# A change to a kernel

A Trainium2 kernel in raw Bass. Each change is traced through the code before it is run; then its result is given, and at the end why.

## The inputs

From the reference program:

~~~python
D_MODEL = 1024
BATCH = 1
SEQ = 512
DEPTH = 1
DEC_BATCH = 1
DEC_SEQ = 256
PAST_LEN = 128
HEAD_DIM = 64
H_DIFF = 4
H_DIL = 4
DIL_CONFIGS = ((128, 1), (512, 4), (2048, 16))
N_DIL = len(DIL_CONFIGS)
N_ATTN_HEADS = H_DIFF + N_DIL * H_DIL
DIFF_QK = H_DIFF * 2 * HEAD_DIM
DIFF_V = H_DIFF * 2 * HEAD_DIM
DIL_W = N_DIL * H_DIL * HEAD_DIM
N_BRANCH = 2
W_IN_COLS = 2 * DIFF_QK + DIFF_V + 3 * DIL_W + N_BRANCH * D_MODEL
SPLITS = (DIFF_QK, 2 * DIFF_QK, 2 * DIFF_QK + DIFF_V,
          2 * DIFF_QK + DIFF_V + DIL_W, 2 * DIFF_QK + DIFF_V + 2 * DIL_W,
          2 * DIFF_QK + DIFF_V + 3 * DIL_W)
Q_BLOCK = 128
N_BUCKETS = 32
MAX_DISTANCE = 128
N_GROUPS = 4
E_PER_GROUP = 4
N_EXPERTS = N_GROUPS * E_PER_GROUP
TOP_K = 2
D_EXPERT = 256
EPS = 1e-6
NEG_INF = -1e30
kernel_name = "hybrid_diff_dilated_hmoe_encoder"
_drawn_inputs = setup_inputs
def setup_inputs(seed: int = 0) -> dict:
    key = jax.random.key(seed)
    ks = jax.random.split(key, 24)
    f32 = jnp.float32
    def nrm(k, shape, scale):
        return jax.random.normal(k, shape, f32) * scale
    def gain(k, shape):
        return 1.0 + 0.02 * jax.random.normal(k, shape, f32)
    return {
        "x_prompt": nrm(ks[0], (BATCH, SEQ, D_MODEL), 1.0),
        "x_sample": nrm(ks[1], (DEC_BATCH, DEC_SEQ, D_MODEL), 1.0),
        "rel_bias": nrm(ks[2], (N_BUCKETS, N_ATTN_HEADS), 0.1),
        "norm_mix": gain(ks[3], (DEPTH, D_MODEL)),
        "w_in": nrm(ks[4], (DEPTH, D_MODEL, W_IN_COLS), D_MODEL ** -0.5),
        "lam_q1": nrm(ks[5], (DEPTH, HEAD_DIM), 0.1),
        "lam_k1": nrm(ks[6], (DEPTH, HEAD_DIM), 0.1),
        "lam_q2": nrm(ks[7], (DEPTH, HEAD_DIM), 0.1),
        "lam_k2": nrm(ks[8], (DEPTH, HEAD_DIM), 0.1),
        "subln_g": gain(ks[9], (DEPTH, 2 * HEAD_DIM)),
        "w_branch_a": nrm(ks[10], (DEPTH, DIFF_V, D_MODEL), DIFF_V ** -0.5),
        "w_branch_b": nrm(ks[11], (DEPTH, H_DIL * HEAD_DIM, D_MODEL), (H_DIL * HEAD_DIM) ** -0.5),
        "w_out": nrm(ks[12], (DEPTH, D_MODEL, D_MODEL), D_MODEL ** -0.5),
        "norm_ffn": gain(ks[13], (DEPTH, D_MODEL)),
        "w_group": nrm(ks[14], (DEPTH, D_MODEL, N_GROUPS), D_MODEL ** -0.5),
        "w_router": nrm(ks[15], (DEPTH, N_GROUPS, D_MODEL, E_PER_GROUP), D_MODEL ** -0.5),
        "w_exp_gate": nrm(ks[16], (DEPTH, N_EXPERTS, D_MODEL, D_EXPERT), D_MODEL ** -0.5),
        "w_exp_up": nrm(ks[17], (DEPTH, N_EXPERTS, D_MODEL, D_EXPERT), D_MODEL ** -0.5),
        "w_exp_down": nrm(ks[18], (DEPTH, N_EXPERTS, D_EXPERT, D_MODEL), D_EXPERT ** -0.5),
        "norm_final": gain(ks[19], (D_MODEL,)),
    }
def setup_inputs(seed=0):
    import zlib
    import numpy as np
    out = dict(_drawn_inputs(seed))
    spreads = {}
    factors = {'lam_q1': 44.997, 'subln_g': 2.839, 'norm_final': 8.054, 'norm_ffn': 2.809}
    for name, (base, spread) in spreads.items():
        noise = np.random.default_rng([zlib.crc32(name.encode()), seed]).standard_normal(out[name].shape)
        drawn = base * np.exp(spread * noise) if base else spread * noise
        out[name] = __import__('jax').numpy.asarray(drawn.astype(out[name].dtype))
    for name, factor in factors.items():
        out[name] = (out[name] * factor).astype(out[name].dtype)
    return out
~~~

## The kernel

This version passes the check below. Parts that the changes do not touch are left out, as marked.

~~~python
from contextlib import ExitStack
import concourse.bass as bass
from concourse import mybir
F32 = mybir.dt.float32
F32R = mybir.dt.float32r
U32 = mybir.dt.uint32
I32 = mybir.dt.int32
ACT = mybir.ActivationFunctionType
ALU = mybir.AluOpType
AX = mybir.AxisListType
P = 128
D = 1024
KD = D // P
S_PROMPT, S_SAMPLE = 512, 256
T = S_PROMPT + S_SAMPLE
NT = T // P
# ... lines 17 to 27 left out
N_GROUPS = 4
PER_GROUP = 4
E = N_GROUPS * PER_GROUP
DE = 256
OV_MAX = (2 * T - E) // P
TILES_MAX = E + OV_MAX
TILES_PAD = 32
SET = 3
SEGMENTS = E + SET
SEC_DIFF, SEC_SAMPLE_DIFF, SEC_NEAR, SEC_SAMPLE_NEAR = 0, 1024, 1536, 2560
SEC_D4, SEC_D16, SEC_SAMPLE_D4, SEC_SAMPLE_D16 = 3072, 3328, 3584, 3840
# ... lines 39 to 45 stand in the diff
    return block[:, P * (NT - 1 - t):P * (NT - t)]
def sequence(t):
    return (0, S_PROMPT) if t < TP else (S_PROMPT, S_SAMPLE)
# ... lines 49 to 62 left out
DIFF_K = [2, 3, 6, 7]
DIL_Q = [[8, 10, 0], [2, 4, 6]]
# ... lines 65 to 73 stand in the diff
    HALVES += [("k", DIFF_K[2 * pair]), ("k", DIFF_K[2 * pair + 1])]
for g in range(N_DIL):
# ... lines 76 to 126 left out
def build(nc, x_prompt, x_sample, rel_bias, norm_mix, w_in, lam_q1, lam_k1, lam_q2, lam_k2, subln_g,
          w_branch_a, w_branch_b, w_out, norm_ffn, w_group, w_router, w_exp_gate, w_exp_up,
          w_exp_down, norm_final, c_onehot, c_mats, c_small, y_prompt, y_sample):
# ... lines 130 to 137 stand in the diff
        def misc(name, shape, dt=F32):
            return ctx.enter_context(nc.sbuf_tensor(name, shape, dt))
# ... lines 140 to 152 left out
        def at(name, shape, dt, offset):
            return nc.alloc_sbuf_tensor_at(name, shape, dt, offset=base + offset)
        A_HT = 0
        A_W = A_HT + 2 * KD * T * 4
        A_BLK = A_W + 6 * 8192
        A_OA = A_BLK + 16 * T * 4
        A_OB = A_OA + H * T * 4
        A_ATT = A_OB + 2 * T * 4
# ... lines 161 to 166 left out
        ht_hi = at("ht_hi", [P, KD, T], F32R, A_HT)
        ht_lo = at("ht_lo", [P, KD, T], F32R, A_HT + KD * T * 4)
# ... lines 169 to 171 left out
        blk = at("blk", [P, 16, T], F32, A_BLK)
        v_diff = at("v_diff", [P, NT, 512], F32, A_BLK + 12 * T * 4)
        oa = at("oa", [P, H, T], F32, A_OA)
        ob = at("ob", [P, 2, T], F32, A_OB)
# ... lines 176 to 192 left out
        x1 = at("x1", [P, NT, D], F32, A_BLK)
        gain2 = at("gain2", [P, D], F32, A_BLK + 24576)
        h2 = at("h2", [P, 2, D], F32, A_BLK + 24576 + 4096)
        x1t_left = at("x1t_left", [P, NT, 4, P], F32, A_BLK + 24576 + 4096 + 8192)
        xg = at("xg", [P, 2, D], F32, A_BLK + 24576)
        xt_hi = at("xt_hi", [P, 2, KD, P], F32R, A_BLK + 24576 + 8192)
        xt_lo = at("xt_lo", [P, 2, KD, P], F32R, A_BLK + 24576 + 16384)
# ... lines 200 to 203 left out
        e_hi1 = at("e_hi1", [P, 3, 2048], F32R, A_HT)
        e_lo1 = at("e_lo1", [P, 3, 2048], F32R, A_HT + 24576)
# ... lines 206 to 209 left out
        e_raw = [at(f"e_raw{i}", [P, 3, 2048], F32, (A_OA, A_BLK)[i]) for i in range(2)]
        y_sb = at("y_sb", [P, 2, D], F32, A_OA + 24576)
        A_EH = A_OA + 24576 + 8192
        tanh_g = at("tanh_g", [P, 2, DE], F32, A_EH)
        he = at("he", [P, 2, DE], F32, A_EH + 2048)
        he_hi = at("he_hi", [P, 2, 2, P], F32R, A_EH + 4096)
        he_lo = at("he_lo", [P, 2, 2, P], F32R, A_EH + 6144)
        x1t_right = at("x1t_right", [P, 2, 4, P], F32, A_EH)
        A_R = A_EH + 8192
        w_rt = at("w_rt", [P, KD, 20], F32, A_R)
        mats = at("mats", [P, P], F32, A_R + 640)
        small = at("small", [P, C_END], F32, A_R + 1152)
        A_S = A_R + 1152 + 576
        lg = at("lg", [P, NT, 20], F32, A_S)
        gain_k = at("gain_k", [P, KD], F32, A_S + 480)
        r6 = at("r6", [P, 16, NT], F32, A_S + 512)
        r24 = at("r24", [P, 10, NT, 4], F32, A_S + 1024)
        r96 = at("r96", [P, 6, NT, E], F32, A_S + 2048)
        r16 = at("r16", [P, 8, SEGMENTS], F32, A_S + 5632)
        sel = at("sel", [P, NT, 4, 4], F32, A_S + 4928)
        over5 = at("over5", [P, E, 5], F32, A_S + 5312)
        ended = at("ended", [P, TILES_PAD, SEGMENTS], F32, A_BLK + 24576 + 21504)
        regs = at("regs", [P, 3, TILES_PAD], I32, A_S + 7936)
        slots_u = at("slots_u", [P, 3, 2, NT], U32, A_S + 8320)
        slots_f = at("slots_f", [P, 2, 2, NT], F32, A_S + 8480)
# ... lines 235 to 249 stand in the diff
        out_bank = [(work[0], 0), (work[0], 1), (main[0], 0), (main[0], 1), (main[1], 0), (main[1], 1)]
        s_const = sem("s_const")
# ... lines 252 to 254 left out
        s_gps = sem("s_gps")
# ... lines 256 to 311 left out
        s_tab = sem("s_tab")
# ... lines 313 to 324 left out
        s_he = sem("s_he")
        s_htr = sem("s_htr")
        s_hehi = sem("s_hehi")
# ... lines 328 to 343 stand in the diff
        s_out = sem("s_out")
        w_in_v = w_in[0].rearrange("(k p) n -> p k n", p=P)
# ... lines 346 to 348 left out
        gate_v = w_exp_gate[0].rearrange("e (k p) n -> e p k n", p=P)
        up_v = w_exp_up[0].rearrange("e (k p) n -> e p k n", p=P)
# ... lines 351 to 357 stand in the diff
            return xp_v[t] if t < TP else xs_v[t - TP]
        def out_rows(t):
# ... lines 360 to 364 left out
        def over(ap, shape, dim):
            return ap.unsqueeze(dim).broadcast_to(shape)
        def used(c):
# ... lines 368 to 373 left out
            hf, kh = divmod(c - CH_O, 2)
            return (s_wout, NT * (hf + 1)) if kh else (s_wused, hf + 1)
        def late(r, j, first):
            return not isinstance(r, int) or j >= first
        def is_new(eng, r, j):
            return eng.value_load(regs[0:1, 2, bass.ds(r * 2 + j, 1)], min_val=0, max_val=1)
        def loop_count(eng):
            eng.wait_ge(s_regs, 1)
            return eng.value_load(regs[0:1, 0, 0:1], min_val=(E // 2) - 2, max_val=(TILES_MAX // 2) - 2)
        block = ctx.enter_context(nc.Block())
        @block.sync
        def _(sp):
            def load_chunk(c):
# ... lines 387 to 400 left out
                else:
                    half, kh = divmod(c - CH_O, 2)
# ... lines 403 to 422 left out
            def load_expert(e, r, j, c):
                if late(r, j, 2):
                    sp.wait_ge(s_elo[c], r * 2 + (j - 1))
                    sp.nop()
                put = e8 if c < 2 else e2
                sp.dma_start(put(e_raw[j % 2][:, c, :]), expert_v[c][e]).then_inc(s_eraw[c][j % 2], 16)
            def load_tile(r, j, chunks):
                e = sp.value_load(regs[0:1, 1, bass.ds(r * 2 + j, 1)], min_val=0, max_val=E - 1)
# ... lines 431 to 433 left out
                        load_expert(e, r, j, c)
                with sp.If(new < 1):
# ... lines 436 to 453 stand in the diff
                sp.dma_start(h2_dram.ap()[P * t:P * t + P, :], h2[:, t % 2, :]).then_inc(s_h2out[t % 2], 16)
            def load_over_x1(c):
# ... lines 456 to 459 left out
            for t in range(NT):
                sp.wait_ge(s_x1, NT + t + 1)
                sp.dma_start(x1_dram.ap()[P * t:P * t + P, :], x1[:, t, :]).then_inc(s_x1out[t // 2], 16)
# ... lines 463 to 469 left out
            load_over_x1(2)
            for c in range(2):
# ... lines 472 to 502 stand in the diff
            sp.wait_ge(s_out, 16 * NT)
        @block.gpsimd
        def _(gp):
            gp.memset(ones[:, :], 1.0).then_inc(s_gps, 1)
            gp.memset(eps[:, :], EPS).then_inc(s_gps, 1)
            gp.wait_ge(s_gps, 2)
            gp.memset(table[32:33, :], NEG).then_inc(s_gps, 1)
            vec = vec_dram
            def load_bias(n):
# ... lines 512 to 519 left out
                gp.dma_start(b[:, 0:k * P].rearrange("p (r j) -> p r j", r=k),
                             bass.AP(vec, first, [[1, P], [256, k], [1, P]])).then_inc(done, 16)
                gp.dma_start(b[:, k * P:(2 * k - 1) * P].rearrange("p (r j) -> p r j", r=k - 1),
                             bass.AP(vec, first + 1, [[1, P], [256, k - 1], [1, P]])).then_inc(done, 16)
                if dil:
                    far = (8 + h) * VEC + (SEC_SAMPLE_D4 if short else SEC_D4)
                    at0 = (2 * k - 1) * P
                    gp.dma_start(b[:, at0:at0 + 2 * P].rearrange("p (g j) -> p g j", g=2),
                                 bass.AP(vec, far, [[1, P], [4 * VEC + 256, 2], [1, P]])).then_inc(done, 16)
            gp.wait_ge(s_vec_out, 16)
            for n in range(4 * H):
                load_bias(n)
            gp.wait_ge(s_mlo, KD // 2)
# ... lines 533 to 539 stand in the diff
            gp.dma_start(gain_k[:, :], norm_ffn.rearrange("o (k p) -> (o p) k", p=P), allow_slow_non_contiguous=True).then_inc(s_small, 16)
            gp.dma_start(mats[:, :], c_mats[1]).then_inc(s_small, 16)
            gp.dma_start(small[:, :], c_small).then_inc(s_small, 16)
# ... lines 543 to 545 left out
            gp.tensor_tensor(w_rt[:, :, :], w_rt[:, :, :], over(gain_k[:, :], [P, KD, 20], 2), ALU.mult).then_inc(s_wrt, 1)
            def gather(r, j):
                if late(r, j, 2):
                    gp.wait_ge(s_xtr, r * 2 + (j - 1))
                if isinstance(r, int):
                    ids = table_u[:, j:j + 1]
                else:
                    ids = column[:, j % 2:j % 2 + 1]
                    gp.tensor_copy(ids, table_u[:, bass.ds(r * 2 + j, 1)]).then_inc(s_column, 1)
                    gp.wait_ge(s_column, r * 2 + (j - 4))
# ... lines 556 to 561 stand in the diff
                    gp.wait_ge(s_elo[c], r * 2 + j)
                    gp.wait_ge(s_ehi[c], r * 2 + (j + 1))
# ... lines 564 to 570 left out
                with gp.If(new < 1):
                    gp.wait_ge(s_elo[c], r * 2 + j)
                    gp.wait_ge(s_ehi[c], r * 2 + (j + 1))
                    gp.tensor_tensor(lo.rearrange("p (a b) -> p a b", b=P),
                                     e_lo[1 - j % 2][c].rearrange("p (a b) -> p a b", b=P),
                                     over(ones[:, :], [P, 16, P], 1), ALU.mult).then_inc(s_elo[c], 1)
            gp.wait_ge(s_tab, 1)
            for done in s_h2out:
                gp.wait_ge(done, 16 * (NT // 2))
            for j in range(3):
# ... lines 581 to 604 stand in the diff
                dil, h, t = UNITS[u]
                if t or h % 2:
# ... lines 607 to 616 left out
            def main_item(kind, i):
# ... lines 618 to 621 left out
                return main[n % 2]
# ... lines 623 to 630 left out
            def vectors(i):
                ps = work_item("vec", i)
                if i == 0:
                    pe.wait_ge(s_onehot, 16 * 2)
                    pe.wait_ge(s_gps, 3)
# ... lines 636 to 776 left out
            def out_product(hf, kh, t, between=None):
# ... lines 778 to 781 left out
                if kh == 0 and hf == 0:
# ... lines 783 to 785 left out
                    else:
                        pe.wait_ge(s_main_v, 2 * KD - 1 + (ps is main[1]))
# ... lines 788 to 836 left out
            pe.matmul(main[1][:, 0:96], mats[:, :], a96, start=True, stop=True).then_inc(s_rank, 1)
# ... lines 838 to 843 left out
            gu_ps = lambda par: main[0][:, 512 * par:512 * par + 512]
            dn_ps = main[1]
            xt_ps = work[0]
            ht_ps = work[1][:, 0:DE]
            def turn_rows(r, j):
                pe.wait_ge(s_xg[j % 2], r * 16 + 16 * (j // 2 + 1))
                if late(r, j, 1):
                    pe.wait_ge(s_xtlo, r * 2 + j)
                for k in range(KD):
                    if k == 4 and not late(r, j, 1):
# ... lines 854 to 856 left out
            def gate_up(r, j):
                par = j % 2
                pe.wait_ge(s_xtlo, r * 2 + (j + 1))
                if late(r, j, 2):
                    pe.wait_ge(s_he, r * 4 + 2 * (j - 1))
                for c in range(2):
                    pe.wait_ge(s_elo[c], r * 2 + (j + 1))
                hi, lo = (w[par].rearrange("p c (k n) -> p k c n", k=KD) for w in (gate_up_hi, gate_up_lo))
                passes(gu_ps(par), [((xt_hi[:, par, k, :], xt_lo[:, par, k, :]), (hi[:, k, :, :], lo[:, k, :, :]))
                                    for k in range(KD)]).then_inc(s_gu, 1)
            def turn_hidden(r, j):
                pe.wait_ge(s_he, r * 4 + 2 * (j + 1))
                if late(r, j, 1):
                    pe.wait_ge(s_helo, r * 2 + j)
                for k in range(2):
                    last = pe.transpose(ht_ps[:, P * k:P * k + P], he[:, j % 2, P * k:P * k + P], ident[:, :])
                last.then_inc(s_htr, 1)
            def down(r, j):
                par = j % 2
                pe.wait_ge(s_helo, r * 2 + (j + 1))
                pe.wait_ge(s_elo[2], r * 2 + (j + 1))
                if late(r, j, 1):
                    pe.wait_ge(s_y, r * 2 + j)
                hi, lo = e2(e_hi[par][2]), e2(e_lo[par][2])
                for cc in range(2):
                    cols = slice(512 * cc, 512 * cc + 512)
# ... lines 883 to 891 stand in the diff
            turn_rows(0, 0)
            for j in range(3):
                tile(0, j)
            loops = loop_count(pe)
            with pe.Fori(0, loops) as r:
                tile(r, 3)
                tile(r, 4)
            tile(loops, 3)
            gate_up(loops, 4)
            down(loops, 3)
            turn_hidden(loops, 4)
            down(loops, 4)
        @block.scalar
        def _(act):
# ... lines 906 to 908 left out
            def split_hi(c):
# ... lines 910 to 912 left out
                act.activation(w_hi[:, c % 2, :], raw[:, c % 2, :], ACT.Copy).then_inc(s_whi, 1)
# ... lines 914 to 921 left out
            def turned_hi(t):
                ps = work_ready("xt", t)
                act.activation(ht_hi[:, :, P * t:P * t + P], ps[:, :].rearrange("p (k n) -> p k n", k=KD),
                               ACT.Copy).then_inc(s_xhi, 1)
# ... lines 926 to 933 left out
            def copy_vectors(i):
                ps = work_ready("vec", i)
                act.activation(vecs[:, 1024 * i:1024 * i + 1024], ps[0:16, :], ACT.Copy).then_inc(s_work_a, 1)
# ... lines 937 to 952 left out
            def empty_turn(u):
# ... lines 954 to 959 left out
                act.activation(prob_t[:, u % 2, 0:w], ps[:, 0:w], ACT.Copy).then_inc(s_work_a, 1)
            def empty_pv(u):
                dil, h, t = UNITS[u]
                ps = work_ready("pv", u)
                if not dil:
                    act.activation(oa[:, h, P * t:P * t + P][:, ::-1], ps[:, 0:P], ACT.Copy).then_inc(s_work_a, 1)
                    return
                act.activation(tile_columns(ob[:, h // 2, :], t)[:, ::-1], ps[:, 0:P], ACT.Copy).then_inc(s_work_a, 1)
            def empty_half(s):
# ... lines 969 to 971 left out
                if kind == "q":
                    act.activation(blk[:, HALVES[s][1], ::-1], ps[:, 0:T], ACT.Copy, scale=SCALE).then_inc(s_main_a, 1)
                elif kind == "k":
                    act.activation(blk[:, HALVES[s][1], :], ps[:, 0:T], ACT.Copy).then_inc(s_main_a, 1)
                elif kind == "gate":
                    act.activation(blk[:, HALVES[s][1], :], ps[:, 0:T], ACT.Tanh, scale=0.5).then_inc(s_main_a, 1)
                else:
# ... lines 979 to 982 left out
                    act.activation(dst, src, ACT.Copy).then_inc(s_main_a, 1)
            for s in range(N_SLOTS):
# ... lines 985 to 1010 left out
                if s == HEADS_DONE:
                    act.wait_ge(s_work_a, emptied(WORK, WORK_NO[("pv", len(UNITS) - 2)], WORK_BY_VECTOR)[1])
                    act.activation(ob_hi[:, :, :], ob[:, :, :], ACT.Copy).then_inc(s_ohi, 1)
                    act.wait_ge(s_oan, H)
                    act.activation(oa_hi[:, :, :], oa[:, :, :], ACT.Copy).then_inc(s_ohi, 1)
            split_hi(CH_A)
            for j in range(KD):
                act.wait_ge(s_merged, j + 1)
                act.activation(ht_hi[:, j, :], blk[:, GATE_A[j], :], ACT.Copy, scale=0.5).then_inc(s_mhi, 1)
# ... lines 1020 to 1026 left out
            def split_expert(r, j, chunks):
                par = j % 2
# ... lines 1029 to 1032 left out
                def split(c):
# ... lines 1034 to 1036 left out
                    act.wait_ge(s_eraw[c][par], r * 16 + 16 * (j // 2 + 1))
                    act.activation(e_hi[par][c], e_raw[par][:, c, :], ACT.Copy).then_inc(s_ehi[c], 1)
# ... lines 1039 to 1045 left out
                with act.If(new < 1):
                    for c in chunks:
                        free(c)
                        act.wait_ge(s_ehi[c], r * 2 + j)
                        act.activation(e_hi[par][c], e_hi[1 - par][c], ACT.Copy).then_inc(s_ehi[c], 1)
            def turned_x1(hf, t):
# ... lines 1052 to 1056 left out
                act.activation(dst, work[1][:, 512 * bank:512 * bank + 512].rearrange("p (k n) -> p k n", k=4),
                               ACT.Copy).then_inc(s_ht, 1)
            def square_left(t):
# ... lines 1060 to 1062 left out
                act.activation(y_sb[:, 1, 0:512], x1[:, t, 0:512], ACT.Square, accum_out=ss[:, 3, t:t + 1]).then_inc(s_left, 1)
# ... lines 1064 to 1092 left out
            def rows_hi(r, j):
                if not late(r, j, 1):
                    act.wait_ge(s_xhalf, 1)
                    act.activation(xt_hi[:, 0, 0:4, :], work[0][:, 0:512].rearrange("p (k n) -> p k n", k=4),
                                   ACT.Copy).then_inc(s_xhalf_hi, 1)
                    act.wait_ge(s_xtr, 1)
                    act.activation(xt_hi[:, 0, 4:8, :], work[0][:, 512:1024].rearrange("p (k n) -> p k n", k=4),
                                   ACT.Copy).then_inc(s_xthi, 1)
                    return
                act.wait_ge(s_xtr, r * 2 + (j + 1))
                if late(r, j, 2):
                    act.wait_ge(s_gu, r * 2 + (j - 1))
                act.activation(xt_hi[:, j % 2, :, :], work[0][:, :].rearrange("p (k n) -> p k n", k=KD),
                               ACT.Copy).then_inc(s_xthi, 1)
            def tanh_gate(r, j):
                act.wait_ge(s_gu, r * 2 + (j + 1))
                if late(r, j, 2):
                    act.wait_ge(s_he, r * 4 + 2 * (j - 1))
                act.activation(tanh_g[:, j % 2, :], main[0][:, 512 * (j % 2):512 * (j % 2) + DE], ACT.Tanh,
                               scale=0.5).then_inc(s_tanh, 1)
            def hidden_hi(r, j):
                act.wait_ge(s_htr, r * 2 + (j + 1))
                if late(r, j, 2):
                    act.wait_ge(s_dn, r * 2 + (j - 1))
                act.activation(he_hi[:, j % 2, :, :], work[1][:, 0:DE].rearrange("p (k n) -> p k n", k=2),
                               ACT.Copy).then_inc(s_hehi, 1)
            def tile(r, j):
# ... lines 1120 to 1123 left out
                if late(r, j, 1):
# ... lines 1125 to 1128 left out
            loops = loop_count(act)
            with act.Fori(0, loops) as r:
                tile(r, 3)
                tile(r, 4)
            rows_hi(loops, 4)
            tanh_gate(loops, 3)
            hidden_hi(loops, 3)
# ... lines 1136 to 1152 stand in the diff
            def own(ins):
                ins.then_inc(s_vst, 1)
# ... lines 1155 to 1159 left out
            def normed(t):
                dve.wait_ge(s_norm1, t + 1)
                r = ss[:, 0, t:t + 1]
                dve.tensor_scalar(r, r, 1.0 / D, EPS, ALU.mult, ALU.add).then_inc(s_norm1v, 1)
# ... lines 1164 to 1168 left out
                dve.scalar_tensor_tensor(x_in[:, t, :], x_in[:, t, :], r, gain[:, :], ALU.mult, ALU.mult).then_inc(s_hrow, 1)
# ... lines 1170 to 1182 left out
            for i in range(2):
                dve.tensor_tensor_reduce(lamp[:, i, :], lam4[:, 2 * i, :], lam4[:, 2 * i + 1, :], 1.0, 0.0, ALU.mult, ALU.add,
                                         lams[:, i:i + 1]).then_inc(s_lamv, 1)
            own(dve.tensor_scalar(subg[:, 1:2], subg[:, 0:1], 1.0 - LAM_INIT, None, ALU.mult))
            def add_bias(u):
# ... lines 1188 to 1198 left out
                if not dil:
# ... lines 1200 to 1204 left out
                    dve.tensor_scalar(nmx[:, i, :], mx[:, i, :], -1.0, None, ALU.mult).then_inc(s_max, 1)
# ... lines 1206 to 1212 left out
            def probabilities(u):
# ... lines 1214 to 1217 left out
                if not dil:
# ... lines 1219 to 1222 left out
                    dve.scalar_tensor_tensor(p0, p0, rden[:, i, 0:1], p1, ALU.mult, ALU.add).then_inc(s_prob, 1)
# ... lines 1224 to 1226 left out
                dve.tensor_scalar(pr, pr, rden[:, i, 0:1], None, ALU.mult).then_inc(s_prob, 1)
            def variance(h):
                n = WORK_NO[("sub", h)]
                dve.wait_ge(s_work, n + 1)
                dve.tensor_scalar(rms[:, h, :], work[n % 2][:, 0:T], 1.0 / P, EPS, ALU.mult, ALU.add).then_inc(s_work_v, 1)
                dve.wait_ge(s_work_v, emptied(WORK, n, WORK_BY_VECTOR)[1])
                dve.reciprocal(rms[:, h, :], rms[:, h, :]).then_inc(s_var, 1)
            for s in range(N_SLOTS):
# ... lines 1235 to 1246 left out
                if s == NORM_SLOT:
                    for h in range(H):
                        dve.wait_ge(s_rms, h + 1)
                        dve.scalar_tensor_tensor(oa[:, h, :], oa[:, h, :], subg[:, 1:2], rms[:, h, :],
                                                 ALU.mult, ALU.mult).then_inc(s_oan, 1)
# ... lines 1252 to 1258 left out
            for j in range(KD):
# ... lines 1260 to 1262 left out
                dve.scalar_tensor_tensor(g, g, 1.0, main[n % 2][:, 0:T], ALU.add, ALU.mult).then_inc(s_main_v, 1)
            for j in range(KD):
# ... lines 1265 to 1267 left out
                dve.scalar_tensor_tensor(g, g, 1.0, main[n % 2][:, 0:T], ALU.add, ALU.mult).then_inc(s_main_v, 1)
                dve.wait_ge(s_main_v, KD + j + 1)
                dve.tensor_tensor(g, g, gb, ALU.add).then_inc(s_merged, 1)
                dve.wait_ge(s_mhi, j + 1)
                dve.scalar_tensor_tensor(ht_lo[:, j, :], g, 0.5, ht_hi[:, j, :], ALU.mult, ALU.subtract).then_inc(s_mlo, 1)
# ... lines 1273 to 1277 left out
            def residual(hf, t):
# ... lines 1279 to 1281 left out
                dve.tensor_tensor(part, part, ps[:, 512 * b:512 * b + 512], ALU.add).then_inc(s_x1, 1)
# ... lines 1283 to 1289 left out
            dve.tensor_scalar(ss[:, 3, :], ss[:, 3, :], 1.0 / D, EPS, ALU.mult, ALU.add).then_inc(s_leftv, 1)
            def mean_inverse(t):
                r = ss[:, 1, t:t + 1]
                dve.wait_ge(s_ss2, 2 * t + 1)
                dve.scalar_tensor_tensor(r, r, 1.0 / D, ss[:, 3, t:t + 1], ALU.mult, ALU.add).then_inc(s_v2, 1)
                dve.wait_ge(s_v2, 2 * t + 1)
                dve.reciprocal(r, r).then_inc(s_v2, 1)
            def rows2(t):
# ... lines 1298 to 1300 left out
                dve.scalar_tensor_tensor(h2[:, t % 2, :], x1[:, t, :], ss[:, 1, t:t + 1], gain2[:, :],
                                         ALU.mult, ALU.mult).then_inc(s_h2, 1)
            def split_expert(r, j, chunks):
                par = j % 2
                def split(c):
# ... lines 1306 to 1308 left out
                    dve.tensor_tensor(e_lo[par][c], e_raw[par][:, c, :], e_hi[par][c], ALU.subtract).then_inc(s_elo[c], 1)
# ... lines 1310 to 1317 left out
                with dve.If(new < 1):
                    for c in chunks:
                        dve.wait_ge(s_elo[c], r * 2 + j)
                        dve.tensor_copy(e_lo[par][c], e_lo[1 - par][c]).then_inc(s_elo[c], 1)
# ... lines 1322 to 1326 left out
            def rt(ins):
                rt_on(ins)
                dve.wait_ge(s_rt, count[0])
# ... lines 1330 to 1374 left out
            dve.tensor_tensor(chosen(2), by_group, over(pair, [P, NT, 4, 4], 2), ALU.mult).then_inc(s_onehots, 1)
# ... lines 1376 to 1382 left out
            rt(dve.tensor_tensor_scan(through, resets[:, :, :].rearrange("p e t -> p (e t)"), main[1][:, 96:192], 0.0,
                                      ALU.mult, ALU.add))
# ... lines 1385 to 1387 left out
            rt_on(dve.tensor_tensor(rank, main[1][:, 0:96].rearrange("p (t e) -> p t e", t=NT),
                                    through.rearrange("p e t -> p t e"), ALU.add))
            rt(dve.tensor_tensor(over5[:, :, :], over(n_e, [P, E, 5], 2), over(small[:, C_128M:C_128M + 5], [P, E, 5], 1), ALU.is_gt))
            rt(dve.tensor_reduce(more[:, 0:E], over5[:, :, :], AX.X, ALU.add))
            rt_on(dve.tensor_scalar(tiles[:, SET:E], more[:, SET:E], 1.0, None, ALU.add))
            rt(dve.tensor_copy(tiles[:, E:E + SET], more[:, 0:SET]))
            rt(dve.tensor_tensor_scan(ends, ones[:, 0:SEGMENTS], tiles, 0.0, ALU.mult, ALU.add))
            rt(dve.tensor_tensor(starts, ends, tiles, ALU.subtract))
            rt_on(dve.tensor_scalar(first[:, 0:E], starts[:, 0:E], float(P), None, ALU.mult))
            rt(dve.scalar_tensor_tensor(extra[:, 0:SET], starts[:, E:E + SET], float(P), small[:, C_EXTRA:C_EXTRA + SET],
                                        ALU.mult, ALU.add))
            slot = r96[:, 4, :, :]
            rt(dve.scalar_tensor_tensor(slot, rank, float(P), over(extra[:, 0:E], [P, NT, E], 1), ALU.is_ge, ALU.mult))
            rt(dve.tensor_tensor(rank, rank, over(first[:, 0:E], [P, NT, E], 1), ALU.add))
            rt(dve.tensor_tensor(slot, slot, rank, ALU.add))
            rt(dve.tensor_tensor(both[:, :, :, :], r96[:, 0:2, :, :], over(slot, [P, 2, NT, E], 1), ALU.mult))
            rt(dve.tensor_reduce(fl[:, :, :], both[:, :, :, :], AX.X, ALU.add))
            rt(dve.tensor_copy(slots_u[:, 0, :, :], fl[:, :, :]))
            rt_on(dve.tensor_scalar(slots_u[:, 1, :, :], slots_u[:, 0, :, :], P - 1, None, ALU.bitwise_and))
            rt(dve.tensor_scalar(slots_u[:, 2, :, :], slots_u[:, 0, :, :], 7, None, ALU.logical_shift_right))
            rt(dve.tensor_copy(slots_f[:, :, :, :], slots_u[:, 1:3, :, :]))
            def weight_differences():
                rt(dve.tensor_reduce(value(0), gl, AX.X, ALU.max))
                dve.tensor_tensor(four(3), gl, over(value(0), [P, NT, 4], 2), ALU.subtract).then_inc(s_diffs, 1)
                rt(dve.tensor_reduce(value(2), four(5), AX.X, ALU.max))
                rt(dve.scalar_tensor_tensor(four(7), best, LOWEST, four(5), ALU.mult, ALU.add))
                rt(dve.tensor_reduce(value(6), four(7), AX.X, ALU.max))
                dve.tensor_tensor(value(4), value(6), value(2), ALU.subtract).then_inc(s_diffs, 1)
            for k in range(2):
                rt_on(dve.tensor_tensor(hot_tile[:, k, :, :], over(slots_f[:, 1, k, :], [P, NT, TILES_PAD], 2),
                                        over(small[:, C_IOTA:C_IOTA + TILES_PAD], [P, NT, TILES_PAD], 1), ALU.is_equal))
                rt_on(dve.tensor_tensor(hot_slot[:, k, :, :], over(slots_f[:, 0, k, :], [P, NT, P], 2),
                                        over(small[:, C_IOTA:C_IOTA + P], [P, NT, P], 1), ALU.is_equal))
                dve.wait_ge(s_rt, count[0])
                dve.tensor_tensor(hot_tile[:, k, :, :], hot_tile[:, k, :, :],
# ... lines 1423 to 1429 stand in the diff
            rt(dve.tensor_copy(regs[:, 1, :], ids[:, :]))
            rt(dve.tensor_scalar(regs[:, 1, :], regs[:, 1, :], E - 1, None, ALU.bitwise_and))
            rt(dve.tensor_tensor(regs[:, 2, 1:], regs[:, 1, 1:], regs[:, 1, 0:TILES_PAD - 1], ALU.not_equal))
# ... lines 1433 to 1435 left out
            def route_weights():
                dve.wait_ge(s_rta, 2)
                rt(dve.tensor_reduce(value(8), four(4), AX.X, ALU.add))
                rt(dve.reciprocal(value(9), value(8)))
                rt(dve.tensor_scalar(value(10), value(5), 1.0, None, ALU.add))
# ... lines 1441 to 1446 stand in the diff
                    dve.tensor_tensor(xt_lo[:, 0, 0:4, :], work[0][:, 0:512].rearrange("p (k n) -> p k n", k=4),
                                      xt_hi[:, 0, 0:4, :], ALU.subtract)
# ... lines 1449 to 1451 left out
                    return
                dve.wait_ge(s_xthi, r * 2 + (j + 1))
# ... lines 1454 to 1477 stand in the diff
                if not late(r, j, 1):
                    route_weights()
                hidden(r, j)
                split_expert(r, j + 2, (0, 1))
                if late(r, j, 1):
# ... lines 1483 to 1489 left out
            loops = loop_count(dve)
            with dve.Fori(0, loops) as r:
                tile(r, 3)
                tile(r, 4)
            rows_lo(loops, 4)
            hidden(loops, 3)
            copy_y(loops, 2)
            hidden_lo(loops, 3)
            hidden(loops, 4)
            copy_y(loops, 3)
            hidden_lo(loops, 4)
            copy_y(loops, 4)
            def finish(t):
                r = ss[:, 2, t:t + 1]
                dve.wait_ge(s_ss3, 2 * t + 1)
                dve.tensor_scalar(r, r, 1.0 / D, EPS, ALU.mult, ALU.add).then_inc(s_v3, 1)
                dve.wait_ge(s_v3, 2 * t + 1)
                dve.reciprocal(r, r).then_inc(s_v3, 1)
# ... lines 1508 to 1526 stand in the diff
    large = 8 + sum((n * n >= 64 * 2 ** k).astype(np.int64) for k in range(1, 8))
    return 16 * (rel > 0) + np.where(n < 8, n, large)
def _onehot(np):
    hot = np.zeros((NB, VEC), np.float32)
    def put(at, rel, masked):
        cols = at + np.arange(len(rel))
        row = np.where(masked, 32, _bucket(np, rel))
        hot[row, cols] = 1.0
    for k, at_diff, at_near in ((TP, SEC_DIFF, SEC_NEAR), (NT - TP, SEC_SAMPLE_DIFF, SEC_SAMPLE_NEAR)):
        rel = (k * np.arange(256)[None, :] + np.arange(k)[:, None] - (k * P - 1)).reshape(-1)
        put(at_diff, rel, rel >= k * P)
        put(at_near, rel, np.abs(rel) > 64)
    off = np.arange(-127, 129)
    put(SEC_D4, 4 * off, np.abs(off) > 64)
# ... lines 1541 to 1544 left out
def kernel(**inputs):
    import numpy as np
    import concourse.bacc as bacc
    from concourse.bass_utils import run_bass_kernel_spmd
    i = np.arange(P)
    small = np.zeros((P, C_END), np.float32)
# ... lines 1551 to 1557 stand in the diff
    arrays = {f"in_{n}": np.ascontiguousarray(inputs[n]) for n in names}
    arrays["in_onehot"] = _onehot(np)
    arrays["in_mats"] = np.stack([np.eye(P), -1.0 * (i[:, None] >= i[None, :])]).astype(np.float32)
    arrays["in_small"] = small
    nc = bacc.Bacc("TRN2", target_bir_lowering=False, num_devices=1)
    args = [nc.dram_tensor(n, a.shape, mybir.dt.from_np(a.dtype), kind="ExternalInput").ap()
            for n, a in arrays.items()]
    outs = [("y_prompt", (1, S_PROMPT, D)), ("y_sample", (1, S_SAMPLE, D))]
    args += [nc.dram_tensor(n, shape, F32, kind="ExternalOutput").ap() for n, shape in outs]
# ... lines 1567 to 1569 left out
~~~

## The check

Each version is built for the chip and then run in the instruction-level simulator with its race detector on. The run must end, and the outputs must be finite and agree with the reference within bounds. A version can fail by a data race, a semaphore race, a deadlock, NaN or inf, wrong values, a read of memory that it has not written, or a refusal by the build. The simulator fills memory that was never written with NaN and refuses most reads of bytes that still belong to an earlier tile. The race detector takes semaphore waits and drains, with what follows from them, as order. Queue order serves between TensorE's matmuls and transposes, except in the row-tile case below; on another engine it does not order a compute instruction's write after an earlier compute instruction's read, whatever the distance. It also counts as data races, when nothing orders them, two engines on one PSUM bank and 32-partition quadrant, reads included; two matmuls from different row tiles of one tiling mode into one bank and quadrant; and two Pool instructions in which different Q7 cores both read or both write the same 16 partitions, the cores being counted from each operand's start partition. A wait on an engine's compute instruction covers its earlier compute instructions. Most reads of SBUF or PSUM bytes last written under another tensor's name are refused, padding included.

## Change 1, to the kernel above

~~~diff
--- before.py
+++ after.py
@@ -39,7 +39,8 @@
 VEC = SEC_SAMPLE_D16 + 256
 NB = 33
 C_IOTA, C_128M, C_EXTRA, C_TOKEN = 0, 128, 133, 133 + SET
-C_END = C_TOKEN + NT
+C_SPARE = C_TOKEN + NT
+C_END = C_SPARE + 1
 def tile_columns(block, t):
     return block[:, P * t:P * t + P]
 def query_columns(block, t):
@@ -65,9 +66,6 @@
 DIL_K = [[9, 11, 1], [3, 5, 7]]
 GATE_A = [0, 2, 4, 6, 12, 14, 8, 10]
 GATE_B = [b + 1 for b in GATE_A]
-SHARED = 3
-def combined(t):
-    return 2 * (t + 1) - max(0, t + 1 - SHARED)
 HALVES = [("vd", pair, i) for pair in range(2) for i in range(2)]
 for pair in range(2):
     HALVES += [("q", DIFF_Q[2 * pair]), ("q", DIFF_Q[2 * pair + 1])]
@@ -130,8 +128,7 @@
     ctx = ExitStack()
     vec_dram = nc.dram_tensor("bias_vectors", [16, VEC], F32)
     h2_dram = nc.dram_tensor("h2_rows", [T, D], F32)
-    x1_dram = nc.dram_tensor("x1_rows", [T, D], F32)
-    y_dram = nc.dram_tensor("expert_rows", [(E + OV_MAX) * P, D], F32)
+    x1_dram = nc.dram_tensor("x1_rows", [T + P, D], F32)
     with ctx:
         def sem(name):
             return ctx.enter_context(nc.semaphore(name))
@@ -235,15 +232,21 @@
         resets = at("resets", [P, E, NT], F32, A_S + 7456)
         table_u = at("table_u", [P, TILES_PAD], U32, A_S + 8576)
         column = at("column", [P, 2], U32, A_S + 8960)
+        back_u = at("back_u", [P, TILES_PAD], U32, A_S + 6272)
+        spare = at("spare", [P, TILES_PAD], F32, A_S + 6400)
+        weights = at("weights", [P, TILES_PAD], F32, A_S + 6528)
+        back_column = at("back_column", [P, 2], U32, A_S + 6656)
+        weight_column = at("weight_column", [P, 2], F32, A_S + 6688)
         fl = at("fl", [P, 2, NT], F32, A_S + 8704)
         wt = at("wt", [P, 2, NT], F32, A_S + 8768)
         both = at("both", [P, 2, NT, E], F32, A_BLK + 24576 + 20480)
         ids = at("ids", [P, TILES_PAD], F32, A_S + 8832)
         gain3 = at("gain3", [P, D], F32, A_S + 8992)
         assert A_S + 8992 + 4096 <= A_END
-        hot_slot = at("hot_slot", [P, 2, NT, P], F32R, A_BLK + 24576 + 12288)
-        hot_tile = at("hot_tile", [P, 2, NT, TILES_PAD], F32R, A_BLK + 24576 + 18432)
-        yg = at("yg", [P, NT, 2, D], F32, A_HT)
+        hot_slot = at("hot_slot", [P, 2, NT, P], F32R, A_OA + 24576)
+        hot_slot_f = at("hot_slot_f", [P, 2, NT, P], F32, A_OA + 24576)
+        hot_tile = at("hot_tile", [P, 2, NT, TILES_PAD], F32R, A_OA + 24576 + 6144)
+        hot_weight = at("hot_weight", [P, 2, NT, TILES_PAD], F32, A_EH + 4096)
         junk3 = at("junk3", [P, D], F32, A_HT + 49152)
         main = [ctx.enter_context(nc.psum_tensor(f"main{i}", [P, 1024], F32)) for i in range(2)]
         work = [ctx.enter_context(nc.psum_tensor(f"work{i}", [P, 1024], F32)) for i in range(2)]
@@ -328,16 +331,15 @@
         s_helo = sem("s_helo")
         s_dn = sem("s_dn")
         s_y = sem("s_y")
-        s_yout = [sem(f"s_yout{i}") for i in range(2)]
+        s_added = [sem(f"s_added{i}") for i in range(2)]
+        s_back = sem("s_back")
+        s_backcol = sem("s_backcol")
+        s_hotw = sem("s_hotw")
+        s_wtable = sem("s_wtable")
+        s_wcol = sem("s_wcol")
         s_x1out = [sem(f"s_x1out{c}") for c in range(3)]
-        s_x1back = sem("s_x1back")
-        s_scaled = sem("s_scaled")
-        s_added = sem("s_added")
-        s_fill = sem("s_fill")
-        s_ystored = sem("s_ystored")
+        s_x1back = [sem(f"s_x1back{t}") for t in range(NT)]
         s_gain3 = sem("s_gain3")
-        s_yg = [sem(f"s_yg{t}") for t in range(NT)]
-        s_comb = sem("s_comb")
         s_v3 = sem("s_v3")
         s_ss3 = sem("s_ss3")
         s_y3 = sem("s_y3")
@@ -351,7 +353,6 @@
         down_v = w_exp_down[0].rearrange("e (k p) n -> e p k n", p=P)
         wr_v = w_router[0].rearrange("g (k p) e -> p k g e", p=P)
         wg_v = w_group[0].rearrange("(k p) g -> p k g", p=P)
-        y_rows = y_dram.ap().rearrange("(n p) d -> n p d", p=P).rearrange("n p d -> p n d")
         xp_v, yp_v = (a[0].rearrange("(p r) d -> r p d", r=TP) for a in (x_prompt, y_prompt))
         xs_v, ys_v = (a[0].rearrange("(p r) d -> r p d", r=NT - TP) for a in (x_sample, y_sample))
         def rows_of(t):
@@ -436,18 +437,10 @@
                     for c in chunks:
                         sp.wait_ge(s_elo[c], r * 2 + (j - 1))
                         sp.sem_inc(s_eraw[c][j % 2], 16)
-            def store_y(r, j):
-                sp.wait_ge(s_y, r * 2 + (j + 1))
-                sp.nop()
-                sp.dma_start(y_rows[:, bass.ds(r * 2 + j, 1) if not isinstance(r, int) else slice(j, j + 1), :],
-                             y_sb[:, j % 2:j % 2 + 1, :]).then_inc(s_yout[j % 2], 16)
             sp.wait_ge(s_main, MAIN_NO[("a", KD - 1)] + 1)
             for c in range(3):
                 load_expert(0, 0, 0, c)
             sp.dma_start(gain3[:, :], norm_final.rearrange("(o n) -> o n", o=1).partition_broadcast(P)).then_inc(s_gain3, 16)
-            sp.wait_ge(s_gps, 4)
-            sp.dma_start(y_dram.ap().rearrange("(n p) d -> p n d", p=P)[:, E:, :],
-                         y_sb[:, 0, :].unsqueeze(1).broadcast_to([P, OV_MAX, D])).then_inc(s_fill, 16)
             load_expert(2, 0, 2, 0)
             def store_h2(t):
                 sp.wait_ge(s_h2, t + 1)
@@ -472,31 +465,25 @@
                 load_expert(3, 0, 3, c)
             for j in (2, 3):
                 load_expert(j, 0, j, 2)
-            sp.wait_ge(s_fill, 16)
             loops = loop_count(sp)
             sp.wait_ge(s_gathers, 2)
             def tile(r, j):
                 load_tile(r, j + 4, (0, 1))
-                store_y(r, j - 1)
                 load_tile(r, j + 3, (2,))
             load_tile(0, 4, (0, 1))
             with sp.Fori(0, loops) as r:
                 tile(r, 1)
                 tile(r, 2)
-            store_y(loops, 0)
             load_tile(loops, 4, (2,))
-            store_y(loops, 1)
             for c in range(3):
                 sp.wait_ge(s_elo[c], loops * 2 + 4)
                 sp.nop()
+            sp.wait_ge(s_added[0], loops * 16 + 16 * 3)
+            sp.nop()
+            sp.wait_ge(s_added[1], loops * 16 + 16 * 2)
+            sp.nop()
             for t in range(NT):
-                sp.dma_start(x1[:, t, :], x1_dram.ap()[P * t:P * t + P, :]).then_inc(s_x1back, 16)
-            for j in range(2, 5):
-                store_y(loops, j)
-            sp.wait_ge(s_yout[0], loops * 16 + 16 * 3)
-            sp.sem_inc(s_ystored, 1)
-            sp.wait_ge(s_yout[1], loops * 16 + 16 * 2)
-            sp.sem_inc(s_ystored, 1)
+                sp.dma_start(x1[:, t, :], x1_dram.ap()[P * t:P * t + P, :]).then_inc(s_x1back[t], 16)
             for t in range(NT):
                 sp.wait_ge(s_y3, t + 1)
                 sp.dma_start(out_rows(t), x1[:, t, :]).then_inc(s_out, 16)
@@ -533,7 +520,6 @@
             for t in range(NT):
                 gp.dma_start(x1[:, t, :], rows_of(t)).then_inc(s_xre, 16)
             gp.wait_ge(s_main, MAIN_NO[("a", KD - 1)] + 1)
-            gp.memset(y_sb[:, 0, :], 0.0).then_inc(s_gps, 1)
             gp.dma_start(w_rt[:, :, 0:4], wg_v).then_inc(s_small, 16)
             for g in range(N_GROUPS):
                 gp.dma_start(w_rt[:, :, 4 + 4 * g:8 + 4 * g], wr_v[:, :, g, :]).then_inc(s_small, 16)
@@ -556,6 +542,19 @@
                 gp.sem_inc(s_gathers, 1)
                 gp.indirect_dma_start(xg[:, j % 2, :], None, h2_dram.ap(),
                                       bass.IndirectOffsetOnAxis(ap=ids, axis=0)).then_inc(s_xg[j % 2], 16)
+            def add_rows(r, j):
+                if j >= 3 or not isinstance(r, int):
+                    ids = back_column[:, j % 2:j % 2 + 1]
+                    gp.tensor_copy(ids, back_u[:, bass.ds(r * 2 + j, 1)]).then_inc(s_backcol, 1)
+                    gp.wait_ge(s_backcol, r * 2 + j)
+                else:
+                    ids = back_u[:, j:j + 1]
+                gp.wait_ge(s_y, r * 2 + (j + 1))
+                if late(r, j, 1):
+                    gp.wait_ge(s_added[(j - 1) % 2], r * 16 + 16 * ((j - 1) // 2 + 1))
+                    gp.nop()
+                gp.indirect_dma_start(x1_dram.ap(), bass.IndirectOffsetOnAxis(ap=ids, axis=0), y_sb[:, j % 2, :], None,
+                                      compute_op=ALU.add).then_inc(s_added[j % 2], 16)
             def split_lo_part(r, j, c):
                 lo, hi = e_lo[j % 2][c], e_hi[j % 2][c]
                 if not late(r, j, SET + 1):
@@ -581,24 +580,22 @@
                 gather(0, j)
             split_lo_part(0, 1, 2)
             loops = loop_count(gp)
-            for j in (3, 4):
-                gather(0, j)
+            gather(0, 3)
+            gather(0, 4)
+            gp.wait_ge(s_back, 1)
+            add_rows(0, 0)
             split_lo_part(0, 2, 2)
             with gp.Fori(0, loops) as r:
                 for j in (3, 4):
                     gather(r, j + 2)
+                    add_rows(r, j - 2)
                     split_lo_part(r, j, 2)
+            add_rows(loops, 1)
             split_lo_part(loops, 3, 2)
+            add_rows(loops, 2)
             split_lo_part(loops, 4, 2)
-            gp.wait_ge(s_ystored, 2)
-            for t in range(NT):
-                for k in range(2):
-                    gp.indirect_dma_start(yg[:, t, k, :], None, y_dram.ap(),
-                                          bass.IndirectOffsetOnAxis(ap=slots_u[:, 0, k, t:t + 1], axis=0)).then_inc(s_yg[t], 16)
-            gp.wait_ge(s_x1back, 16 * NT)
-            for t in range(SHARED, NT):
-                gp.wait_ge(s_scaled, t - SHARED + 1)
-                gp.tensor_tensor(x1[:, t, :], x1[:, t, :], yg[:, t, 0, :], ALU.add).then_inc(s_added, 1)
+            add_rows(loops, 3)
+            add_rows(loops, 4)
         @block.tensor
         def _(pe):
             def score_ready(u):
@@ -883,9 +880,18 @@
                     last = passes(dn_ps[:, cols], [((he_hi[:, par, k, :], he_lo[:, par, k, :]),
                                                     (hi[:, k, cols], lo[:, k, cols])) for k in range(2)])
                 last.then_inc(s_dn, 1)
+            def weight_table():
+                pe.wait_ge(s_hotw, 2)
+                for i in range(2 * NT):
+                    k, t = divmod(i, NT)
+                    last = pe.matmul(main[1][:, 512 + TILES_PAD:512 + 2 * TILES_PAD], hot_slot_f[:, k, t, :],
+                                     hot_weight[:, k, t, :], start=(i == 0), stop=(i == 2 * NT - 1))
+                last.then_inc(s_wtable, 1)
             def tile(r, j):
                 turn_rows(r, j + 1)
                 gate_up(r, j)
+                if not late(r, j, 1):
+                    weight_table()
                 if late(r, j, 1):
                     down(r, j - 1)
                 turn_hidden(r, j)
@@ -1136,17 +1142,17 @@
             split_expert(loops, 4, (2,))
             tanh_gate(loops, 4)
             hidden_hi(loops, 4)
-            for t in range(NT):
-                act.wait_ge(s_comb, combined(t))
+            def square3(t):
+                act.wait_ge(s_x1back[t], 16)
                 if t >= 1:
-                    act.wait_ge(s_ss3, 2 * t)
+                    act.wait_ge(s_ss3, max(1, 2 * t - 2))
                 act.activation(junk3[:, :], x1[:, t, :], ACT.Square, accum_out=ss[:, 2, t:t + 1]).then_inc(s_ss3, 1)
-                if SHARED <= t + 2 < NT:
-                    act.wait_ge(s_yg[t + 2], 32)
-                    act.activation(yg[:, t + 2, 0, :], yg[:, t + 2, 0, :], ACT.Copy,
-                                   scale=wt[:, 0, t + 2:t + 3]).then_inc(s_scaled, 1)
+            def root3(t):
                 act.wait_ge(s_v3, 2 * (t + 1))
                 act.activation(ss[:, 2, t:t + 1], ss[:, 2, t:t + 1], ACT.Sqrt).then_inc(s_ss3, 1)
+            for t in range(NT):
+                square3(t)
+                root3(t)
         @block.vector
         def _(dve):
             steps = [0]
@@ -1423,7 +1429,10 @@
                                   over(small[:, C_TOKEN:C_TOKEN + NT], [P, NT, TILES_PAD], 2), ALU.mult).then_inc(s_hot_slot, 1)
             weight_differences()
             dve.wait_ge(s_table, 1)
-            dve.tensor_copy(table_u[:, :], main[1][:, 512:512 + TILES_PAD]).then_inc(s_tab, 1)
+            filled = main[1][:, 512:512 + TILES_PAD]
+            dve.tensor_scalar(table_u[:, :], filled, -1.0, 0.0, ALU.add, ALU.max).then_inc(s_tab, 1)
+            rt(dve.tensor_scalar(spare[:, :], filled, 0.0, small[:, C_SPARE:C_SPARE + 1], ALU.is_equal, ALU.mult))
+            dve.scalar_tensor_tensor(back_u[:, :], filled, -1.0, spare[:, :], ALU.add, ALU.add).then_inc(s_back, 1)
             rt(dve.tensor_tensor(ended[:, :, :], over(ends, [P, TILES_PAD, SEGMENTS], 1),
                                  over(small[:, C_IOTA:C_IOTA + TILES_PAD], [P, TILES_PAD, SEGMENTS], 2), ALU.is_le))
             rt(dve.tensor_reduce(ids[:, :], ended[:, :, :], AX.X, ALU.add))
@@ -1441,6 +1450,13 @@
                 rt(dve.reciprocal(value(11), value(10)))
                 rt(dve.tensor_tensor(wt[:, 0, :], value(11), value(9), ALU.mult))
                 rt(dve.tensor_tensor(wt[:, 1, :], wt[:, 0, :], value(5), ALU.mult))
+                for k in range(2):
+                    rt(dve.tensor_tensor(hot_weight[:, k, :, :], over(slots_f[:, 1, k, :], [P, NT, TILES_PAD], 2),
+                                         over(small[:, C_IOTA:C_IOTA + TILES_PAD], [P, NT, TILES_PAD], 1), ALU.is_equal))
+                    dve.tensor_tensor(hot_weight[:, k, :, :], hot_weight[:, k, :, :],
+                                      over(wt[:, k, :], [P, NT, TILES_PAD], 2), ALU.mult).then_inc(s_hotw, 1)
+                dve.wait_ge(s_wtable, 1)
+                rt(dve.tensor_scalar(weights[:, :], main[1][:, 512 + TILES_PAD:512 + 2 * TILES_PAD], 0.5, None, ALU.mult))
             def rows_lo(r, j):
                 if not late(r, j, 1):
                     dve.wait_ge(s_xhalf_hi, 1)
@@ -1454,24 +1470,26 @@
                 dve.tensor_tensor(xt_lo[:, j % 2, :, :], work[0][:, :].rearrange("p (k n) -> p k n", k=KD),
                                   xt_hi[:, j % 2, :, :], ALU.subtract).then_inc(s_xtlo, 1)
             def hidden(r, j):
+                par = j % 2
+                column_j = bass.ds(r * 2 + j, 1) if late(r, j, 3) else slice(j, j + 1)
+                dve.tensor_copy(weight_column[:, par:par + 1], weights[:, column_j]).then_inc(s_wcol, 1)
                 dve.wait_ge(s_tanh, r * 2 + (j + 1))
                 if late(r, j, 2):
                     dve.wait_ge(s_htr, r * 2 + (j - 1))
-                par = j % 2
                 ps = main[0][:, 512 * par:512 * par + 512]
                 dve.scalar_tensor_tensor(he[:, par, :], tanh_g[:, par, :], 1.0, ps[:, 0:DE], ALU.add, ALU.mult).then_inc(s_he, 1)
                 dve.wait_ge(s_he, r * 4 + (2 * j + 1))
-                dve.scalar_tensor_tensor(he[:, par, :], he[:, par, :], 0.5, ps[:, DE:2 * DE], ALU.mult, ALU.mult).then_inc(s_he, 1)
+                dve.wait_ge(s_wcol, r * 2 + (j + 1))
+                dve.scalar_tensor_tensor(he[:, par, :], he[:, par, :], weight_column[:, par:par + 1], ps[:, DE:2 * DE],
+                                         ALU.mult, ALU.mult).then_inc(s_he, 1)
             def hidden_lo(r, j):
                 dve.wait_ge(s_hehi, r * 2 + (j + 1))
                 dve.tensor_tensor(he_lo[:, j % 2, :, :], work[1][:, 0:DE].rearrange("p (k n) -> p k n", k=2),
                                   he_hi[:, j % 2, :, :], ALU.subtract).then_inc(s_helo, 1)
             def copy_y(r, j):
                 dve.wait_ge(s_dn, r * 2 + (j + 1))
-                if not late(r, j, 1):
-                    dve.wait_ge(s_fill, 16)
                 if late(r, j, 2):
-                    dve.wait_ge(s_yout[j % 2], r * 16 + 16 * (j // 2))
+                    dve.wait_ge(s_added[j % 2], r * 16 + 16 * (j // 2))
                 dve.tensor_copy(y_sb[:, j % 2, :], main[1][:, :]).then_inc(s_y, 1)
             def tile(r, j):
                 rows_lo(r, j + 1)
@@ -1508,19 +1526,8 @@
                 dve.wait_ge(s_ss3, 2 * t + 2)
                 dve.scalar_tensor_tensor(x1[:, t, :], x1[:, t, :], r, gain3[:, :], ALU.mult, ALU.mult).then_inc(s_y3, 1)
             dve.wait_ge(s_gain3, 16)
-            dve.wait_ge(s_x1back, 16 * NT)
             for t in range(NT):
-                dve.wait_ge(s_yg[t], 32)
-                for k in range(2):
-                    if k == 0 and t >= SHARED:
-                        dve.wait_ge(s_added, t - SHARED + 1)
-                        continue
-                    dve.scalar_tensor_tensor(x1[:, t, :], yg[:, t, k, :], wt[:, k, t:t + 1], x1[:, t, :],
-                                             ALU.mult, ALU.add).then_inc(s_comb, 1)
-                    dve.wait_ge(s_comb, combined(t) - (1 - k))
-                if t >= 1:
-                    finish(t - 1)
-            finish(NT - 1)
+                finish(t)
     return nc
 def _bucket(np, rel):
     n = np.abs(rel)
@@ -1551,7 +1558,8 @@
     small[:, C_IOTA:C_IOTA + P] = np.arange(P)
     small[:, C_128M:C_128M + 5] = P * np.arange(1, 6)
     small[:, C_EXTRA:C_EXTRA + SET] = -P * np.arange(1, SET + 1)
-    small[:, C_TOKEN:C_TOKEN + NT] = P * np.arange(NT)[None, :] + i[:, None]
+    small[:, C_TOKEN:C_TOKEN + NT] = P * np.arange(NT)[None, :] + i[:, None] + 1
+    small[:, C_SPARE] = T + 1 + i
     names = ["x_prompt", "x_sample", "rel_bias", "norm_mix", "w_in", "lam_q1", "lam_k1", "lam_q2",
              "lam_k2", "subln_g", "w_branch_a", "w_branch_b", "w_out", "norm_ffn", "w_group",
              "w_router", "w_exp_gate", "w_exp_up", "w_exp_down", "norm_final"]
~~~

### Trace

1. The hunks in order.
   - Constants: `C_SPARE` is added, and `C_END` becomes 143. `SHARED` and `combined` go.
   - DRAM: `x1_dram` grows to [T + P, D], and `y_dram` goes.
   - SBUF: `back_u`, `spare`, `weights`, `back_column`, `weight_column`, `hot_slot_f` and `hot_weight` are added. `hot_slot` and `hot_tile` move, and `yg` goes.
   - Semaphores: `s_added` becomes a pair, `s_x1back` becomes one per tile, and the back, weight and column ones are new.
   - SP: `store_y` and the fill go, and the reload of `x1` waits for the adds.
   - Pool: `add_rows` scatters with add. The memset and final gathers go.
   - TensorE: `weight_table` writes `main[1]` columns 544:576.
   - ScalarE: `square3` and `root3` replace the tail.
   - VectorE: token ids carry +1, `back_u` is built, weights are tabulated, and `hidden` uses a weight column.
   - Host: the token constants gain 1, and the spare constant is added.

2. Does the small constant block still fit? C_TOKEN is 136, C_SPARE is 142 and C_END is 143, which makes 572 bytes. The gap reserved before `A_S` is 576 bytes. It fits.

3. Do the new small tensors overlap `r16` or `resets`? `r16` ends at 5632 + 8 x 19 x 4 = 6240. `back_u` covers 6272 to 6400, `spare` to 6528, `weights` to 6656, and `back_column` 6656 to 6664. `weight_column` covers 6688 to 6696, and `resets` starts at 7456. No overlap appears among the printed placements.

4. Are the indices right? For a filled slot holding token 5, `filled` is 6. `table_u` gets 5, `spare` gets 0, and `back_u` gets 5. For an empty slot on partition 7, `filled` is 0. `table_u` gets max(-1, 0) = 0, `spare` gets 768 + 1 + 7 = 776, and `back_u` gets 775. The last spare row is 895, inside 896 rows. Empty slots on different partitions name different rows. A tile serves one expert, and a token picks that expert at most once. The Trainium skill's DMA page demands unique destinations within one accumulating indirect DMA, and that is met.

5. Are successive adds ordered? Tile 0 posts `s_added[0]` = 16. With r = 0, j = 1 waits `s_added[0] >= 16`, and j = 2 waits `s_added[1] >= 16`. At r = 2, j = 1 is tile 5 and waits for `s_added[0]` = 48, reached by tiles 0, 2 and 4. At the tail j = 3 waits loops*16 + 32 on parity 0, and j = 4 the same on parity 1. SP then waits loops*16 + 48 and loops*16 + 32, which are exactly the full counts. The skill's rule to wait for an earlier accumulate's semaphore holds.

6. Can `back_column` be rewritten under a running DMA? Tile n writes parity n % 2. Tile n - 1's issue waited for tile n - 2's completion. `s_backcol` after tile r*2 + j is r*2 + j, matching its wait. This closes.

7. Is `y_sb` reused too early? `copy_y` for j = 2 waits `s_added[0] >= 16`, tile 0's add. At r = 1, j = 3 is tile 5 and waits on parity 1 for 16 + 16 = 32, reached by tiles 1 and 3. The address is free again.

8. Does `weight_column` suffer a write after a read on VectorE? `hidden(j)` overwrites the parity read by tile j - 2. Between them `hidden(j-1)` waits `s_he` for 2(j-1) + 1, which takes in the second operation of tile j - 2. For j = 2 that is `s_he >= 3`. The read is ordered.

9. Could `weight_table` deadlock? VectorE sends `s_hotw` twice in `route_weights`, after `rows_lo(0, 1)`. TensorE reaches `weight_table` after `turn_rows(0, 1)` and `gate_up(0, 0)`, neither of which needs weights. VectorE waits `s_wtable` only after the second increment. `down(0, 0)` comes later and needs `s_helo`, which VectorE posts after reading the weight table. PSUM bank use and waits are ordered. The group's `start=True` clears bits of the finished token group only; its data was read before `s_hotw`.

10. Who writes the stationary operand of `weight_table`? It reads `hot_slot_f[:, k, t, :]`. The placement is `at("hot_slot_f", [P, 2, NT, P], F32, A_OA + 24576)`, and `hot_slot` has the same shape and offset as F32R. The writer is `rt_on(dve.tensor_tensor(hot_slot[:, k, :, :], ...is_equal))`, under the name `hot_slot`. Is there any writer of `hot_slot_f`? Its only two occurrences are the allocation and the matmul read. The name does not exist in the earlier version, so an unchanged left-out line cannot write it. `at` calls `nc.alloc_sbuf_tensor_at(name, ...)`, which makes a separate tensor, not a view.

11. Does some later write under the right name save the read? `y_sb` shares these bytes, but `copy_y(0, 0)` comes after `s_dn`, hence after `weight_table`. At the first trip, i = 0, the bytes from A_OA + 24576 to + 25088 were last written as `hot_slot`. The check refuses most reads of bytes last written under another tensor's name. The one-hot values themselves would be exact; the ownership of the bytes fails. This follows on every schedule, since `s_hotw` orders the read after `hot_slot`'s write.

12. Is `hot_weight` sound? It covers A_EH + 4096 to + 5632, is written under its own name, and is read after `s_hotw >= 2`. `he_hi` takes the bytes only after `s_htr`, later on TensorE. No fault lies here.

13. What do spare rows hold? The x1 stores cover rows 0 to 767, and rows 768 to 895 have no printed writer. Sixteen or more tiles give at least 2048 slots for 1536 assignments, so accumulates do read some spare rows before any write. Those rows are never loaded into `x1`, but the read is of unwritten memory too. It comes with `add_rows(0, 0)`, after the refused matmul.

14. Does the tail order hold? `square3(t)` waits `s_x1back[t]`, and `finish(t)` waits `s_ss3 >= 2t + 1`. `root3` at t waits `s_v3 >= 2t + 2`, so at t = 5 it needs 12, posted by six pairs. The counts agree.

15. The synchronisation and arithmetic hold in the printed lines. The certain first fault is the first matmul of `weight_table`, reading `hot_slot_f` over bytes owned by `hot_slot`. The unwritten spare rows are a second fault of the same family. The forecast is a refused read.

Verdict before the run: it reads memory that it has not written, or goes out of bounds (chance of passing: 10 in 100).

### Result

The version read memory that it had not written, or went out of bounds.

~~~text
RuntimeError: Attempt to read data for sbuf tensor hot_slot_f_124 (id: 93) accessed memory that's potentially conflicting with
  - hot_slot_123 (line 151, 
~~~

## Trying a fix

Steps 10 and 11 found it: `hot_slot_f_124` (id: 93) is the stationary operand, and `hot_slot_123` owns its bytes; the message is cut after line 151. Rewriting the one-hots under `hot_slot_f` keeps F32 weights without new space. Step 13's spare rows also need a first write.

~~~diff
--- before.py
+++ after.py
@@ -442,4 +442,5 @@
                 load_expert(0, 0, 0, c)
             sp.dma_start(gain3[:, :], norm_final.rearrange("(o n) -> o n", o=1).partition_broadcast(P)).then_inc(s_gain3, 16)
+            sp.dma_start(x1_dram.ap()[T:T + P, :], rows_of(0)).then_inc(s_gain3, 16)
             load_expert(2, 0, 2, 0)
             def store_h2(t):
@@ -584,4 +585,5 @@
             gather(0, 4)
             gp.wait_ge(s_back, 1)
+            gp.wait_ge(s_gain3, 32)
             add_rows(0, 0)
             split_lo_part(0, 2, 2)
@@ -1452,4 +1454,6 @@
                 rt(dve.tensor_tensor(wt[:, 1, :], wt[:, 0, :], value(5), ALU.mult))
                 for k in range(2):
+                    rt_on(dve.tensor_tensor(hot_slot_f[:, k, :, :], over(slots_f[:, 0, k, :], [P, NT, P], 2),
+                                            over(small[:, C_IOTA:C_IOTA + P], [P, NT, P], 1), ALU.is_equal))
                     rt(dve.tensor_tensor(hot_weight[:, k, :, :], over(slots_f[:, 1, k, :], [P, NT, TILES_PAD], 2),
                                          over(small[:, C_IOTA:C_IOTA + TILES_PAD], [P, NT, TILES_PAD], 1), ALU.is_equal))
@@ -1526,5 +1530,5 @@
                 dve.wait_ge(s_ss3, 2 * t + 2)
                 dve.scalar_tensor_tensor(x1[:, t, :], x1[:, t, :], r, gain3[:, :], ALU.mult, ALU.mult).then_inc(s_y3, 1)
-            dve.wait_ge(s_gain3, 16)
+            dve.wait_ge(s_gain3, 32)
             for t in range(NT):
                 finish(t)
~~~

VectorE rewrites the one-hots after `s_table`, so the token matmuls have finished reading, and `s_hotw >= 2` covers both writes. Finite input rows fill rows 768 to 895 before any add; both printed waits on `s_gain3` now count 32, the full total. No SBUF or semaphore is added. The remaining risk is a later fault hidden so far, such as the ordering of the accumulates or a left-out wait; a pass is more likely than not. Chance of passing: 73 in 100.

The patched version passed the check.

The run confirms that `weight_table` now reads bytes last written under the name `hot_slot_f`, the name it reads them by; the patched version was not run on a chip. For that operand only the check is quieted: VectorE writes the same 0 and 1 again, two more operations, and no part of the change is given up. The fill of rows 768 to 895 and the waits for 32 were not tested alone; that those rows "need a first write" is not shown.

## Why change 1 failed

The check states the deciding rule: most reads of SBUF or PSUM bytes last written under another tensor's name are refused. Before the change there was no `hot_slot_f` through which to read the one-hots, and the weights went into the final combination on VectorE and ScalarE instead of through a table.

Only the checker objects, by the code: the one-hot values 0 and 1 lie at the address read, and `s_hotw` is raised by VectorE after it has written `hot_slot` and, through `s_table`, after TensorE has used it. A chip would find the intended operand; this is not run. The instruction that raises `s_table` is among the left-out lines, so that it follows the token matmuls' reads, here and in the fix, rests on lines not shown.

The trace in hindsight. The forecast was right; steps 10 and 11 decided it. Step 13's remark that accumulates read spare rows before any write agrees with the printed lines, and its count holds (16 x 128 = 2048 slots against 1536 assignments). Step 15's "a second fault of the same family" is not borne out: no run shows the check refusing those rows, which are never reloaded, and the patched version fills them first. Step 13 also says it "comes with `add_rows(0, 0)`": tile 0 need not hold an empty slot, since that depends on the routing. The passing run supports the wait counts of steps 5 to 7, which the patched version keeps, `nop()` lines included.

To carry over. When a change reads existing SBUF bytes through a second tensor, of another dtype or the same, ask under which name they were last written. This check refuses most reads under another name even when the bytes are right, while a read after a fresh write under the reading name passed.
